# A change to a kernel

A Trainium2 kernel in raw Bass. Each change is traced through the code before it is run; then its result is given, and at the end why.

## The inputs

From the reference program:

~~~python
D_MODEL = 1024
BATCH = 1
SEQ = 128
DEPTH = 2
DEC_BATCH = 1
DEC_SEQ = 512
PAST_LEN = 128
GRID_W = 64
D_MIX = D_MODEL
D_ATTN = D_MIX // 2
D_CONV = D_MIX - D_ATTN
N_HEADS = 4
HEAD_DIM = D_ATTN // (2 * N_HEADS)
V_DIM = 2 * HEAD_DIM
CONV_W = 3
D_FF = 2816
ROPE_BASE = 10000.0
EPS = 1e-6
Q_BLOCK = 128
N_MOD = 6
D_IN = 3 * D_ATTN + 3 * D_CONV
SPLITS = (D_ATTN, 2 * D_ATTN, 3 * D_ATTN, 3 * D_ATTN + D_CONV, 3 * D_ATTN + 2 * D_CONV)
kernel_name = 'hybrid_diffattn_shortconv_dit_step'
_drawn_inputs = setup_inputs
def setup_inputs(seed: int = 0) -> dict:
    key = jax.random.key(seed)
    ks = jax.random.split(key, 24)
    f32 = jnp.float32
    nrm = lambda k, shape, s: jax.random.normal(k, shape, f32) * s
    return {
        'x_prompt': nrm(ks[0], (BATCH, SEQ, D_MODEL), 1.0),
        'x_sample': nrm(ks[1], (DEC_BATCH, DEC_SEQ, D_MODEL), 1.0),
        'cache_k': nrm(ks[2], (DEC_BATCH, DEPTH, PAST_LEN, N_HEADS, 2, HEAD_DIM), 1.0),
        'cache_v': nrm(ks[3], (DEC_BATCH, DEPTH, PAST_LEN, N_HEADS, V_DIM), 1.0),
        'c': nrm(ks[4], (DEC_BATCH, D_MODEL), 1.0),
        'c_ctx': nrm(ks[5], (D_MODEL,), 1.0),
        'w_mod': nrm(ks[6], (DEPTH, D_MODEL, N_MOD * D_MODEL), D_MODEL ** -0.5),
        'b_mod': nrm(ks[7], (DEPTH, N_MOD * D_MODEL), 0.02),
        'norm1_g': 1.0 + nrm(ks[8], (DEPTH, D_MODEL), 0.02),
        'w_in': nrm(ks[9], (DEPTH, D_MODEL, D_IN), D_MODEL ** -0.5),
        'q_norm_g': 1.0 + nrm(ks[10], (DEPTH, HEAD_DIM), 0.02),
        'k_norm_g': 1.0 + nrm(ks[11], (DEPTH, HEAD_DIM), 0.02),
        'lambda_q1': nrm(ks[12], (DEPTH, HEAD_DIM), 0.1),
        'lambda_k1': nrm(ks[13], (DEPTH, HEAD_DIM), 0.1),
        'lambda_q2': nrm(ks[14], (DEPTH, HEAD_DIM), 0.1),
        'lambda_k2': nrm(ks[15], (DEPTH, HEAD_DIM), 0.1),
        'subln_g': 1.0 + nrm(ks[16], (DEPTH, V_DIM), 0.02),
        'conv_w': nrm(ks[17], (DEPTH, CONV_W, D_CONV), CONV_W ** -0.5),
        'conv_norm_g': 1.0 + nrm(ks[18], (DEPTH, D_CONV), 0.02),
        'w_out': nrm(ks[19], (DEPTH, D_MIX, D_MODEL), D_MIX ** -0.5),
        'norm2_g': 1.0 + nrm(ks[20], (DEPTH, D_MODEL), 0.02),
        'w_up': nrm(ks[21], (DEPTH, D_MODEL, 2 * D_FF), D_MODEL ** -0.5),
        'ffn_conv_w': nrm(ks[22], (DEPTH, CONV_W, 2 * D_FF), CONV_W ** -0.5),
        'w_down': nrm(ks[23], (DEPTH, D_FF, D_MODEL), D_FF ** -0.5),
    }
def setup_inputs(seed=0):
    import zlib
    import numpy as np
    out = dict(_drawn_inputs(seed))
    spreads = {}
    factors = {'norm1_g': 2.932,
     'q_norm_g': 8.0,
     'lambda_q1': 3.171,
     'lambda_q2': 4.166,
     'lambda_k2': 5.615,
     'subln_g': 6.35,
     'conv_norm_g': 5.401,
     'norm2_g': 3.163}
    for name, (base, spread) in spreads.items():
        noise = np.random.default_rng([zlib.crc32(name.encode()), seed]).standard_normal(out[name].shape)
        drawn = base * np.exp(spread * noise) if base else spread * noise
        out[name] = __import__('jax').numpy.asarray(drawn.astype(out[name].dtype))
    for name, factor in factors.items():
        out[name] = (out[name] * factor).astype(out[name].dtype)
    return out
~~~

## The kernel

This version passes the check below. Parts that the changes do not touch are left out, as marked.

~~~python
import math
from contextlib import ExitStack
import concourse.bass as bass
import numpy as np
from concourse import mybir
F32 = mybir.dt.float32
F32R = mybir.dt.float32r
ALU = mybir.AluOpType
ACT = mybir.ActivationFunctionType
AX = mybir.AxisListType
ds = bass.ds
P = 128
D = 1024
KT = D // P
DEPTH = 2
SEQ, DEC, PAST = 128, 512, 128
NH, HD, VD = 4, 64, 128
# ... lines 18 to 22 left out
SCALE = HD ** -0.5
T = 644
HALF = T // 2
C_PROMPT, C_SAMPLE = 1, 130
TOK_TILES = [C_PROMPT] + [C_SAMPLE + P * i for i in range(DEC // P)]
NT = len(TOK_TILES)
# ... lines 29 to 33 left out
B_SUM, C_SUM = 6, 400
N_KEY = PAST + DEC
TILE_SEQ = [0] + [1] * (DEC // P)
K_PROMPT, K_PAST, K_SAMPLE = 0, SEQ, SEQ + PAST
UC = 256
SLOT = KT * UC
# ... lines 40 to 44 left out
N_SPLIT = 54
SPLIT_SLOT = N_SPLIT // 2
# ... lines 47 to 53 stand in the diff
LAG = 3
QUAD = 32
# ... lines 56 to 78 left out
V_BMOD, V_N1, V_N2, V_CONV, V_CNG, V_SUB, V_FFN = 0, 48, 56, 64, 76, 80, 128
V_FT = 2 * FF // P
V_N = V_FFN + 3 * V_FT
ROUNDS = NH * NT
HALVES = 24
N_SMALL = 15
YT_BANKS = [2, 3, 6, 7, 0, 1, 4, 5, 2, 3]
# ... lines 86 to 93 stand in the diff
                norm2_g, w_up, ffn_conv_w, w_down, ident_in, rope_in, y_prompt, y_sample, new_k, new_v):
    ctx = ExitStack()
    with ctx:
        def sb(name, shape, dt=F32, scope=None):
            return (scope or ctx).enter_context(nc.sbuf_tensor(name, shape, dt))
# ... lines 99 to 107 stand in the diff
        rms5 = sb("rms5", [P, NT])
        ssq = sb("ssq", [P, T])
        sq = sb("sq", [P, T])
        diag = sq
        tmp = sb("tmp", [P, 2, T])
        ident = sb("ident", [P, P])
        ones = sb("ones", [P, P])
        junk = sb("junk", [P, VD])
# ... lines 116 to 130 stand in the diff
        mx = sb("mx", [P, 2, 2])
        nbias = sb("nbias", [P, 2, 2])
        sums = sb("sums", [P, 2, 2])
        rec = sb("rec", [P, 2, 2])
# ... lines 135 to 149 left out
        xin = sb("xin", [P, NT, D], scope=stage)
# ... lines 151 to 165 left out
        crow = sb("crow", [P, P], scope=setup)
# ... lines 167 to 170 left out
        ps = ctx.enter_context(nc.psum_tensor("ps", [P, 8, 512], F32))
        scores = ps[:, 2:5, :].rearrange("p b n -> p (b n)")
        probsT = ps[:, 5:7, :].rearrange("p b n -> p (b n)")
        tmp_t = tmp[:, :, :].rearrange("p a n -> p (a n)")[:, 0:KT * P].rearrange("p (k n) -> p k n", n=P)
        tmp_h = tmp[:, :, :].rearrange("p a (b n) -> p (a b) n", n=HALF)
# ... lines 176 to 181 stand in the diff
        mod_used = sem("mod_used")
        row_read, modT_full, mod_ready = sem("row_read"), sem("modT_full"), sem("mod_ready")
        c_in, small_in, ffn_in, x_in, kv_in, out_done = (
            sem(s) for s in ("c_in", "small_in", "ffn_in", "x_in", "kv_in", "out_done"))
        bank3_first = sem("bank3_first")
        sq_added, y_out = sem("sq_added"), sem("y_out")
        const_ready, silu_c, setup_full, setup_read = (sem("const_ready"), sem("silu_c"), sem("setup_full"),
                                                       sem("setup_read"))
        lam_ready, lam_exp, cT_ready = sem("lam_ready"), sem("lam_exp"), sem("cT_ready")
        xT_full, xT_read = sem("xT_full"), sem("xT_read")
        x_ready, sq_ready, ssq_ready = sem("x_ready"), sem("sq_ready"), sem("ssq_ready")
        stat_full, rms_ready = sem("stat_full"), sem("rms_ready")
        sum_ready = sem("sum_ready")
        diag_ready, rb_full = sem("diag_ready"), sem("rb_full")
        tmp_ready, hh_ready, h_ready = sem("tmp_ready"), sem("hh_ready"), sem("h_ready")
        qkv_full, qkv_read, qsq_ready, qsum_ready, qrms_ready, qk_ready, qkT_full, qkT_read, v_ready = (
            sem(s) for s in ("qkv_full", "qkv_read", "qsq_ready", "qsum_ready", "qrms_ready", "qk_ready",
                             "qkT_full", "qkT_read", "v_ready"))
        nk_out = sem("nk_out")
        conv_full, cg_read, xb_read = sem("conv_full"), sem("cg_read"), sem("xb_read")
        qk_full, max_ready, exp_done, a_ready, aT_full, aT_ready, pv_full, o_read = (
            sem(s) for s in ("qk_full", "max_ready", "exp_done", "a_ready", "aT_full", "aT_ready", "pv_full",
                             "o_read"))
        orms_ready, on_ready, oT_full, oT_hi, oT_read, mix_ready = (
            sem(s) for s in ("orms_ready", "on_ready", "oT_full", "oT_hi", "oT_read", "mix_ready"))
        out_full = sem("out_full")
        up_read, taps_ready, silu_ready, gm_ready, gh_ready, g_ready = (
            sem(s) for s in ("up_read", "taps_ready", "silu_ready", "gm_ready", "gh_ready", "g_ready"))
        dn_read = sem("dn_read")
        yT_full, yT_read = sem("yT_full"), sem("yT_read")
        block = ctx.enter_context(nc.Block())
        def done(l, n):
# ... lines 214 to 219 stand in the diff
        w_out_v = w_out.rearrange("l (t p) n -> p (l t) n", p=P)
        w_up_v = w_up.rearrange("l (t p) n -> p (l t) n", p=P)
        w_down_v = w_down.rearrange("l (t p) n -> p (l t) n", p=P)
        w_mod_v = w_mod.rearrange("l (t p) n -> p (l t) n", p=P)
        @block.sync
        def _(sp):
            def load(b, src, t0, tiles, cols, width):
                hf = tiles // 2
                dst = raw[:, b, 0:tiles * width].rearrange("p (t n) -> p t n", n=width)
# ... lines 229 to 240 stand in the diff
                def free_of_mod(k):
                    sp.wait_ge(mod_used, l * MOD_LAYER + (MOD_PRE + k))
                def split_unit(n):
                    if n < C_U + 6:
                        if n < C_U:
                            col = n * UC
                        else:
                            pair, kind = divmod(n - C_U, 3)
                            col = 3 * D_ATTN + D_CONV * (1, 2, 0)[kind] + pair * UC
                        load(n % 2, w_in_v, l * KT, KT, col, UC)
                    else:
                        load(n % 2, w_out_v, l * KT, KT, (n - O_U) * UC, UC)
                def up_unit(b, j):
                    dst = raw[:, b, :].rearrange("p (s t n) -> p s t n", s=2, n=P)
                    for s in range(2):
                        sp.dma_start(dst[:, s, :, :], w_up_v[:, ds(l * KT, KT), ds(s * FF + j * P, P)]
                                     ).then_inc(raw_full[b], 16)
# ... lines 258 to 266 stand in the diff
                    kind, n = ORDER[l][r]
                    if kind == "mod":
# ... lines 269 to 280 left out
                for i in range(0, CHUNKS[0] // 2 - 2):
                    for b in range(2):
                        sp.wait_ge(split_full[b], l * SPLIT_SLOT + ((UP_U[0] + 2) // 2 + 2) + i)
# ... lines 284 to 309 left out
            for j in range(2 * NT):
                kh, t = divmod(j, NT)
                sp.wait_ge(yT_read, j + 1)
                dst = y_prompt[0] if t == 0 else y_sample[0, (t - 1) * P:t * P, :]
# ... lines 314 to 316 left out
        def _(pool):
# ... lines 318 to 321 left out
            for l in range(DEPTH):
                pool.wait_ge(stat_full, 3 * l + 1)
                pool.dma_start(kc[:, :], ck[:, ds(l, 1), :].rearrange("p a n -> p (a n)")).then_inc(kv_in, 16)
                pool.dma_start(v[:, 1, :], cv[:, ds(l, 1), :].rearrange("p a n -> p (a n)")).then_inc(kv_in, 16)
                pool.wait_ge(qk_ready, 2 * NT * l + NT + 1)
                pool.dma_start(nk[:, ds(l, 1), :].rearrange("p a n -> p (a n)"), qn[:, 0, :]).then_inc(nk_out, 16)
                pool.wait_ge(v_ready, NT * l + 1)
                pool.dma_start(nv[:, ds(l, 1), :].rearrange("p a n -> p (a n)"), v[:, 0, :]).then_inc(out_done, 16)
# ... lines 330 to 334 left out
        def _(pe):
            mm = nc.tensor.matmul
            def gemm(out, b, kt, width, col, mov_hi, mov_lo):
                wh = w_hi[:, b, 0:kt * width].rearrange("p (t n) -> p t n", n=width)
                wl = w_lo[:, b, 0:kt * width].rearrange("p (t n) -> p t n", n=width)
                for k in range(kt):
                    mm(out, wh[:, k, col:col + P], mov_hi(k), start=k == 0, stop=False)
                    mm(out, wh[:, k, col:col + P], mov_lo(k), start=False, stop=False)
# ... lines 343 to 355 stand in the diff
                        ins = mm(ps[QUAD * q:QUAD * (q + 1), mod_bank(l, h), u * UC:(u + 1) * UC], cT[:, k, :],
                                 wu[:, k, :], start=part == 0, stop=part == 1)
                ins.then_inc(mod_used, 1)
            def mod_turn(l, h):
                if l is None:
                    pe.wait_ge(row_read, h + 1)
                else:
                    pe.wait_ge(row_read, MOD_LAYER_G * l + h + (MOD_PRE_G + 1))
                for t in range(4):
                    ins = nc.tensor.transpose(ps[:, mod_bank(l, h), t * P:(t + 1) * P],
                                              mod_row[:, t * P:(t + 1) * P], ident[:, :])
                ins.then_inc(modT_full, 1)
            def stat(l, which):
                pe.wait_ge(ssq_ready, 3 * l + (1 + which))
                for last, part in enumerate((ssq, sq)):
                    if last and which != 1:
                        pe.wait_ge(sq_ready, 16 * l + KT * (1 + which // 2))
                    for t in range(NT):
                        c0 = C_SUM + NT * last + t
                        ins = mm(ps[:, B_SUM, c0:c0 + 1], part[:, TOK_TILES[t]:TOK_TILES[t] + P], ones[:, 0:1],
                                 start=True, stop=True)
                ins.then_inc(stat_full, 1)
            def spread(l, which):
                for t, off, n, h, p0 in TILE_CUTS:
                    if off == 0:
                        pe.wait_ge(diag_ready, 3 * NT * l + (NT * which + t + 1))
                    ins = mm(ps[:, B_RMS[which][h], p0:p0 + n], ones[:, :], diag[:, t * P + off:t * P + off + n],
                             start=True, stop=True)
                    if off + n == P:
                        ins.then_inc(rb_full, 1)
            pe.sem_inc(unit_done[0], 1)
# ... lines 387 to 393 stand in the diff
                    if k >= 3:
                        pe.wait_ge(xT_read, k - 2)
                    for t in range(4):
                        ins = nc.tensor.transpose(ps[:, bank, t * P:(t + 1) * P], xin[:, 1 + t, k * P:(k + 1) * P],
                                                  ident[:, :])
# ... lines 399 to 436 stand in the diff
                    wl = w_lo[:, b, :].rearrange("p (t n) -> p t n", n=UC)
                    out = ps[:, t, c0:c0 + UC]
# ... lines 439 to 722 left out
        def _(act):
            A = nc.scalar.activation
            def rows(l, h):
                act.wait_ge(mod_used, 2 * h + 2 if l is None else MOD_LAYER * l + (MOD_PRE + 2 * h + 2))
                if l is None and h:
                    act.wait_ge(modT_full, h)
                A(mod_row[:, :], ps[:, mod_bank(l, h), :], ACT.Copy).then_inc(row_read, 1)
            act.wait_ge(const_ready, 1)
# ... lines 731 to 738 stand in the diff
            small = [(rope[:, :, :, :], rope_in)]
            for src, r0, n in ((b_mod, V_BMOD, 48), (norm1_g, V_N1, KT), (norm2_g, V_N2, KT),
                               (conv_norm_g, V_CNG, 4), (subln_g, V_SUB, 1)):
# ... lines 742 to 748 left out
            for dst, src in small:
                act.dma_start(dst, src).then_inc(small_in, 16)
            for l in range(DEPTH):
# ... lines 752 to 787 stand in the diff
                                             TILE_SEQ[t])], 0)
                        if t == 3 and k == 3:
                            rows(l, 0)
                def qk_copy(n):
                    bank = 5 if n == 0 else 5 + (n - 1) % NT % 2
                    if n == 0:
                        dst = kT[:, :, K_PAST:K_PAST + P]
                    elif n <= NT:
                        dst = qT[:, :, (n - 1) * P:n * P]
                    else:
                        t = n - 1 - NT
                        c0 = K_PROMPT if t == 0 else K_SAMPLE + (t - 1) * P
                        dst = kT[:, :, c0:c0 + P]
                    act.wait_ge(qkT_full, 11 * l + (n + 1))
                    A(dst, ps[:, bank, :].rearrange("p (s n) -> p s n", n=P), ACT.Copy).then_inc(qkT_read, 1)
# ... lines 803 to 840 left out
                for i in range(HALVES):
# ... lines 842 to 856 left out
                    if i < ROUNDS:
# ... lines 858 to 862 left out
                        for s in range(2):
                            ins = A(probs[:, i % 2, s, 0:w], scores[:, s * N_KEY:s * N_KEY + w], ACT.Exp,
                                    bias=nbias[:, i % 2, s:s + 1], scale=SCALE,
                                    accum_out=sums[:, i % 2, s:s + 1])
                        ins.then_inc(exp_done, 1)
                    if 2 <= i < ROUNDS + 2:
# ... lines 869 to 873 left out
                        if r == ROUNDS - 1:
                            act.drain()
                            A(ssq_o[:, :], ssq_o[:, :], ACT.Sqrt, bias=eps[:, :], scale=1.0 / VD
                              ).then_inc(orms_ready, 1)
                for t in range(NT):
# ... lines 879 to 885 stand in the diff
                for h in range(2):
                    for k in range(4):
# ... lines 888 to 892 left out
                def square(k, i=None):
                    act.wait_ge(x_ready, at(16 * l + (KT + k + 1), i, 2))
                    kx = at(k % KT * T, i, 2 * T)
                    A(sq[:, :], xf[:, ds(kx, T)] if i is not None else xf[:, kx:kx + T], ACT.Square
                      ).then_inc(sq_ready, 1)
# ... lines 898 to 913 left out
                def up_post(c, b, i, j, nxt_size):
# ... lines 915 to 920 left out
                    A(ub[:, :, :].rearrange("p s (h n) -> p (s h) n", h=2), both, ACT.Copy)
# ... lines 922 to 928 stand in the diff
                    act.wait_ge(taps_ready, at(22 * l + (gate + 1), i, 2))
                    A(cen[:, 0, :], cen[:, 0, :], ACT.Silu).then_inc(silu_ready, 1)
                    act.wait_ge(gm_ready, at(22 * l + (gate + 1), i, 2))
                    A(g_hi[:, j * T:(j + 1) * T] if i is None else g_hi[:, ds(i * (2 * T) + j * T, T)],
                      gt[:, :], ACT.Copy).then_inc(gh_ready, 1)
# ... lines 934 to 956 left out
            for j in range(2 * NT):
                act.wait_ge(yT_full, j + 1)
                kh, t = divmod(j, NT)
                A(xin[:, t, kh * 512:(kh + 1) * 512], ps[:, YT_BANKS[j], :], ACT.Copy).then_inc(yT_read, 1)
        @block.vector
        def _(dve):
            V = nc.vector
            def mod_post(l, h):
                dve.wait_ge(modT_full, h + 1 if l is None else MOD_LAYER_G * l + (MOD_PRE_G + h + 1))
                vec = h // 2 if l is None else (h // 2 + 2) % NMOD
                c0 = vec * KT + 4 * (h % 2)
# ... lines 968 to 974 stand in the diff
                V.tensor_reduce(half, ps[:, mod_bank(l, h), :].rearrange("p (t q m) -> p t m q", q=4, m=QUAD)[
                    :, :, 0:2, :], axis=AX.X, op=ALU.add)
                dve.drain()
                V.tensor_tensor(half, half, bias.unsqueeze(2).broadcast_to([P, 4, 2]), ALU.add
                                ).then_inc(mod_ready, 1)
            V.memset(crow[:, :], 0.0)
            dve.drain()
# ... lines 982 to 986 left out
            dve.drain()
            dve.sem_inc(const_ready, 1)
            for b in range(2):
                dve.sem_inc(split_full[b], 1)
# ... lines 991 to 1008 stand in the diff
            dve.wait_ge(setup_full, 4)
            V.tensor_copy(lamb[:, :, :, :].rearrange("p a l n -> p (a l n)"), ps[:, 4, :]).then_inc(setup_read, 1)
            dve.wait_ge(setup_full, 5)
            V.tensor_copy(qkg[:, :, :, :].rearrange("p a l n -> p (a l n)"), ps[:, 5, 0:256]
                          ).then_inc(setup_read, 1)
            dve.drain()
# ... lines 1015 to 1020 left out
            dve.drain()
            V.tensor_reduce(lam_s[:, :], lamp[:, :, :, :].rearrange("p a l n -> p (a l) n"), axis=AX.X, op=ALU.add
                            ).then_inc(lam_ready, 1)
            dve.wait_ge(lam_exp, 1)
            V.tensor_tensor(neglam[:, :], lam_s[:, DEPTH:2 * DEPTH], lam_s[:, 0:DEPTH], ALU.subtract)
            dve.drain()
            for l in range(DEPTH):
# ... lines 1028 to 1074 stand in the diff
                    for i in range(KT + LAG):
                        if i < KT:
                            if i >= count:
                                dve.drain()
# ... lines 1079 to 1084 left out
                        if i >= LAG:
                            k = i - LAG
                            dve.wait_ge(hh_ready, NORMED * l + (base + k + 1))
                            for c, m, p0, s, h, ph in segs:
                                ins = V.scalar_tensor_tensor(
                                    out=h_lo[:, k, c:c + m], in0=slots[:, k % count, p0:p0 + m],
                                    scalar=modv[:, vec, k, s:s + 1], in1=h_hi[:, k, c:c + m].bitcast(F32),
# ... lines 1092 to 1111 stand in the diff
                            return ap.rearrange("p (a m n) -> p a m n", m=2, n=16)[:, :, m, :]
                        V.tensor_tensor(member(rope_q[:, a, 1, :, :].rearrange("p t n -> p (t n)"), m),
# ... lines 1114 to 1122 left out
                for p in range(3):
# ... lines 1124 to 1126 left out
                    for t in range(NT if p < 2 else 0):
# ... lines 1128 to 1138 left out
                        dve.drain()
                        V.tensor_tensor(groups(q), groups(q),
                                        st8[:, n % 2, :].unsqueeze(2).broadcast_to([P, 8, HD]), ALU.mult)
                        dve.drain()
                        if t < NT - 1:
# ... lines 1144 to 1150 stand in the diff
                                        rope_q[:, p, 0, t - 1, :].unsqueeze(1).broadcast_to([P, 8, HD]), ALU.mult)
                        for m in range(2):
# ... lines 1153 to 1157 left out
                        dve.drain()
                        V.tensor_tensor(qn[:, t, :], rt[:, 0, :], rt[:, 1, :], ALU.add).then_inc(qk_ready, 1)
# ... lines 1160 to 1162 left out
                for i in range(HALVES):
                    unit, tile, h = i // 4, (i % 4) // 2, i % 2
                    pair, kind = divmod(unit, 3)
                    if 1 <= i < ROUNDS + 1:
                        r = (i - 1) % 2
                        w = P if (i - 1) % NT == 0 else N_KEY
# ... lines 1169 to 1175 stand in the diff
                                               scalar=rec[:, r, 1:2], in1=probs[:, r, 0, 0:w], op0=ALU.mult,
                                               op1=ALU.add).then_inc(a_ready, 1)
                    if i == ROUNDS + 2:
                        dve.wait_ge(orms_ready, l + 1)
                        V.reciprocal(ssq_o[:, :], ssq_o[:, :])
                        dve.drain()
                        V.tensor_tensor(o[:, :, :], o[:, :, :],
                                        ssq_o[:, :].unsqueeze(2).broadcast_to([P, ROUNDS, VD]),
                                        ALU.mult).then_inc(on_ready, 1)
# ... lines 1185 to 1191 left out
                    if kind == 1:
                        dve.wait_ge(cg_read, 8 * l + (4 * pair + i % 4 + 1))
                        V.tensor_tensor(z[:, cols], ps[:, h, 0:HALF], z[:, cols], ALU.mult).then_inc(xb_read, 1)
# ... lines 1195 to 1201 stand in the diff
                                dve.drain()
                                V.scalar_tensor_tensor(out=tap[:, tile, 1:T - 1], in0=z[:, off:off + T - 2],
                                                       scalar=cw(j), in1=tap[:, tile, 1:T - 1], op0=ALU.mult,
                                                       op1=ALU.add)
                            dve.drain()
                    elif kind == 2:
# ... lines 1208 to 1210 left out
                        if h:
                            dve.drain()
                            if k == 0:
                                V.tensor_tensor(ssq[:, :], y[:, k, :], y[:, k, :], ALU.mult)
                            else:
                                ins = V.tensor_tensor(sq[:, :], y[:, k, :], y[:, k, :], ALU.mult)
                                if k == 3:
                                    ins.then_inc(ssq_ready, 1)
                                dve.drain()
                                if k < 3:
                                    V.tensor_tensor(ssq[:, :], ssq[:, :], sq[:, :], ALU.add)
                                    dve.drain()
                    if i < ROUNDS:
# ... lines 1224 to 1227 left out
                        dve.drain()
                        V.tensor_scalar(nbias[:, i % 2, :], mx[:, i % 2, :], -SCALE, None, ALU.mult
                                        ).then_inc(max_ready, 1)
                    if i % 4 == 0 and unit:
                        split_lo(C_U + unit + 1)
                for t in range(NT):
                    c0 = TOK_TILES[t]
# ... lines 1235 to 1241 stand in the diff
                        reciprocals(1)
                split_lo(C_U + 7)
                for h in range(2):
                    dve.wait_ge(rb_full, 3 * NT * l + (NT + (NT if h else 3)))
                    segs = [(c0, n, p0) for c0, n, hf, p0, s in PIECES if hf == h]
                    for i in range(4 + LAG):
# ... lines 1248 to 1254 stand in the diff
                        if i >= LAG:
                            k = i - LAG
# ... lines 1257 to 1261 left out
                    dve.drain()
# ... lines 1263 to 1302 left out
                def up_post(c, b, i, j, nxt_size):
# ... lines 1304 to 1307 left out
                    for tap_i, off in ((0, 0), (2, 2)):
                        for s in range(2):
# ... lines 1310 to 1316 stand in the diff
                    ins.then_inc(taps_ready, 1)
                    if i is None:
                        split_lo(n + 2, i, nxt_size)
                    dve.wait_ge(silu_ready, at(22 * l + (gate + 1), i, 2))
                    V.tensor_tensor(gt[:, :], cen[:, 0, :], cen[:, 1, :], ALU.mult).then_inc(gm_ready, 1)
                    dve.wait_ge(gh_ready, at(22 * l + (gate + 1), i, 2))
                    dst, hi = ((g_lo[:, j * T:(j + 1) * T], g_hi[:, j * T:(j + 1) * T]) if i is None else
                               (g_lo[:, ds(i * (2 * T) + j * T, T)], g_hi[:, ds(i * (2 * T) + j * T, T)]))
                    V.tensor_tensor(dst, gt[:, :], hi.bitcast(F32), ALU.subtract).then_inc(g_ready, 1)
# ... lines 1326 to 1384 left out
~~~

## The check

Each version is built for the chip and then run in the instruction-level simulator with its race detector on. The run must end, and the outputs must be finite and agree with the reference within bounds. A version can fail by a data race, a semaphore race, a deadlock, NaN or inf, wrong values, a read of memory that it has not written, or a refusal by the build. The simulator fills memory that was never written with NaN and refuses most reads of bytes that still belong to an earlier tile. The race detector takes semaphore waits and drains, with what follows from them, as order. Queue order serves between TensorE's matmuls and transposes, except in the row-tile case below; on another engine it does not order a compute instruction's write after an earlier compute instruction's read, whatever the distance. It also counts as data races, when nothing orders them, two engines on one PSUM bank and 32-partition quadrant, reads included; two matmuls from different row tiles of one tiling mode into one bank and quadrant; and two Pool instructions in which different Q7 cores both read or both write the same 16 partitions, the cores being counted from each operand's start partition. A wait on an engine's compute instruction covers its earlier compute instructions. Most reads of SBUF or PSUM bytes last written under another tensor's name are refused, padding included.

## Change 1, to the kernel above

~~~diff
--- before.py
+++ after.py
@@ -47,7 +47,7 @@
 MOD_PRE = 8
 MOD_LAYER = 24
 RAW_SLOT = (N_SPLIT + MOD_LAYER) // 2
-RAW_PRE = MOD_PRE // 2
+RAW_PRE = 0
 MOD_PRE_G, MOD_LAYER_G = MOD_PRE // 2, MOD_LAYER // 2
 NORM1, MIXN, NORM2 = NT * KT, 2 * 4, 2 * KT
 NORMED = NORM1 + MIXN + NORM2
@@ -86,8 +86,9 @@
 YT_WAITS = {0: 4, 4: 7, NT: KT}
 OT_BANKS = [2, 3, 4, 0, 1]
 MOD_BANK = 7
+PRE_BANKS = [7, 0, 1, 2]
 def mod_bank(l, h):
-    return MOD_BANK - (h % 2) if l is None else MOD_BANK
+    return PRE_BANKS[h] if l is None else MOD_BANK
 LAM_INIT = [0.8 - 0.6 * math.exp(-0.3 * i) for i in range(DEPTH)]
 def hybrid_step(nc, x_prompt, x_sample, cache_k, cache_v, c_sample, c_ctx, w_mod, b_mod, norm1_g, w_in, q_norm_g,
                 k_norm_g, lambda_q1, lambda_k1, lambda_q2, lambda_k2, subln_g, conv_w, conv_norm_g, w_out,
@@ -99,9 +100,14 @@
         def sem(name):
             return ctx.enter_context(nc.semaphore(name))
         x = sb("x", [P, KT, T])
+        early = ExitStack()
+        pre_h = sb("pre_h", [P, MOD_PRE // 2, SLOT], scope=early)
+        early.close()
         h_hi = sb("h_hi", [P, KT, T], F32R)
         h_lo = sb("h_lo", [P, KT, T], F32R)
         raw = sb("raw", [P, 2, SLOT])
+        pre_w = sb("pre_w", [P, MOD_PRE // 2, SLOT], scope=early)
+        early.close()
         w_hi = sb("w_hi", [P, 2, SLOT], F32R)
         w_lo = sb("w_lo", [P, 2, SLOT], F32R)
         aT = sb("aT", [P, N_KEY])
@@ -116,15 +122,12 @@
         rope = sb("rope", [P, 2, 4, HD])
         rope_q = sb("rope_q", [P, 2, 2, 4, HD])
         vecs = sb("vecs", [P, DEPTH, V_N])
-        vl = sb("vl", [P, V_N])
         modv = sb("modv", [P, NMOD, KT, 2])
         gain = sb("gain", [P, KT, 2])
         cT = sb("cT", [P, KT, QUAD])
         mod_row = sb("mod_row", [P, 2 * UC])
         qkg = sb("qkg", [P, 2, DEPTH, HD])
-        qkg_l = sb("qkg_l", [P, 2, HD])
         neglam = sb("neglam", [P, DEPTH])
-        neglam_l = sb("neglam_l", [P, 1])
         lam_s = sb("lam_s", [P, 4])
         eps = sb("eps", [P, 1])
         st8 = sb("st8", [P, 2, 8])
@@ -176,6 +179,7 @@
         xf = x[:, :, :].rearrange("p t n -> p (t n)")
         mf = modv[:, :, :, :].rearrange("p v t s -> p (v t s)")
         raw_full = [sem("raw_full0"), sem("raw_full1")]
+        pre_full = [sem("pre_full%d" % u) for u in range(MOD_PRE)]
         hi_done = [sem("hi_done0"), sem("hi_done1")]
         split_full = [sem("split_full0"), sem("split_full1")]
         unit_done = [sem("unit_done0"), sem("unit_done1")]
@@ -214,6 +218,8 @@
             return 1 + l * SPLIT_SLOT + n // 2 + 1
         def usable(l, n):
             return l * SPLIT_SLOT + n // 2 + 2
+        def pre_unit(u):
+            return pre_w[:, u, :] if u < MOD_PRE // 2 else pre_h[:, u - MOD_PRE // 2, :]
         def landed(l, r):
             return 32 * (RAW_PRE + 1) + l * (32 * RAW_SLOT) + 32 * (r // 2)
         w_in_v = w_in.rearrange("l (t p) n -> p (l t) n", p=P)
@@ -229,12 +235,21 @@
                 for s in range(2):
                     sp.dma_start(dst[:, s * hf:(s + 1) * hf, :],
                                  src[:, ds(t0 + s * hf, hf), ds(cols, width)]).then_inc(raw_full[b], 16)
-            for u in range(MOD_PRE):
-                if u >= 2:
-                    sp.wait_ge(mod_used, u - 1)
-                load(u % 2, w_mod_v, 0, KT, u * UC, UC)
-            sp.wait_ge(mod_used, MOD_PRE - 1)
+            def pre_load(u):
+                dst = pre_unit(u).rearrange("p (t n) -> p t n", n=UC)
+                for s in range(2):
+                    sp.dma_start(dst[:, s * 4:(s + 1) * 4, :], w_mod_v[:, s * 4:(s + 1) * 4, u * UC:(u + 1) * UC]
+                                 ).then_inc(pre_full[u], 16)
+            sp.dma_start(xin[:, 0, :], x_prompt[0]).then_inc(x_in, 16)
+            sp.dma_start(xin[:, 1:NT, :], x_sample[0].rearrange("(t p) n -> p t n", p=P)).then_inc(x_in, 16)
+            for u in range(4):
+                pre_load(u)
             load(0, w_in_v, 0, KT, 0, UC)
+            for u in range(4, 6):
+                pre_load(u)
+            load(1, w_in_v, 0, KT, UC, UC)
+            for u in range(6, MOD_PRE):
+                pre_load(u)
             for l in range(DEPTH):
                 def free_of_split(n):
                     sp.wait_ge(split_full[n % 2], usable(l, n))
@@ -258,9 +273,9 @@
                 def mod_unit(j, slot):
                     layer, unit = (l, j + 8) if j < 16 else (l + 1, j - 16)
                     load(slot, w_mod_v, layer * KT, KT, unit * UC, UC)
-                sp.wait_ge(mod_used, l * MOD_LAYER + MOD_PRE)
-                sp.wait_ge(split_full[1], l * SPLIT_SLOT + 1)
-                split_unit(1)
+                if l:
+                    sp.wait_ge(split_full[1], l * SPLIT_SLOT + 1)
+                    split_unit(1)
                 for r in range(2, len(ORDER[l])):
                     before, j = ORDER[l][r - 2]
                     free_of_split(j) if before == "split" else free_of_mod(j + 1)
@@ -343,13 +358,14 @@
                     ins = mm(out, wl[:, k, col:col + P], mov_hi(k), start=False, stop=k == kt - 1)
                 return ins
             def mod_sum(l, h, u, b, landed_at):
-                pe.wait_ge(raw_full[b], landed_at)
-                if u == 0:
-                    if l is not None:
+                if l is None:
+                    pe.wait_ge(pre_full[2 * h + u], 32)
+                    wu = pre_unit(2 * h + u).rearrange("p (t n) -> p t n", n=UC)
+                else:
+                    pe.wait_ge(raw_full[b], landed_at)
+                    wu = raw[:, b, :].rearrange("p (t n) -> p t n", n=UC)
+                    if u == 0:
                         pe.wait_ge(mod_ready, MOD_LAYER_G * l + h + MOD_PRE_G)
-                    elif h > 1:
-                        pe.wait_ge(mod_ready, h - 1)
-                wu = raw[:, b, :].rearrange("p (t n) -> p t n", n=UC)
                 for part in range(2):
                     for q in range(4):
                         k = 4 * part + q
@@ -387,7 +403,7 @@
             pe.sem_inc(unit_done[1], 1)
             def pre_sum(h):
                 for u in range(2):
-                    mod_sum(None, h, u, u, 32 * (h + 1))
+                    mod_sum(None, h, u, None, None)
             def x_sample(ks):
                 for k in ks:
                     bank = (2 + k) % 5
@@ -399,38 +415,38 @@
                     ins.then_inc(xT_full, 1)
             pe.wait_ge(c_in, 48)
             pe.wait_ge(silu_c, 1)
-            nc.tensor.transpose(ps[:, 0, 0:P], crow[:, :], ident[:, :]).then_inc(setup_full, 1)
-            pe.wait_ge(cT_ready, 1)
-            pre_sum(0)
+            nc.tensor.transpose(ps[:, 7, 0:P], crow[:, :], ident[:, :]).then_inc(setup_full, 1)
             pe.wait_ge(x_in, 32)
-            pe.wait_ge(setup_read, 1)
             for j in range(2):
                 for t in range(4):
                     ins = nc.tensor.transpose(ps[:, j, t * P:(t + 1) * P],
                                               xin[:, 0, (4 * j + t) * P:(4 * j + t + 1) * P], ident[:, :])
                 ins.then_inc(xT_full, 1)
+            x_sample(range(0, KT))
+            pe.wait_ge(cT_ready, 1)
+            pre_sum(0)
             mod_turn(None, 0)
-            pre_sum(1)
             pe.wait_ge(small_in, 16 * N_SMALL)
             pe.wait_ge(ffn_in, 64)
+            pe.wait_ge(xT_read, 2 + KT)
             for l in range(DEPTH):
                 for r in range(3):
                     ins = nc.tensor.transpose(ps[:, 2 + l, r * P:(r + 1) * P], vrow[:, l, r, :], ident[:, :])
                 ins.then_inc(setup_full, 1)
             mm(ps[:, 4, :], ones[0:1, :], brow[0:1, 0:512], start=True, stop=True).then_inc(setup_full, 1)
             mm(ps[:, 5, 0:256], ones[0:1, :], brow[0:1, 512:768], start=True, stop=True).then_inc(setup_full, 1)
+            pre_sum(1)
             mod_turn(None, 1)
             pe.wait_ge(setup_read, 5)
-            x_sample(range(0, 3))
-            pre_sum(2)
-            x_sample(range(3, 5))
-            mod_turn(None, 2)
-            x_sample(range(5, KT))
-            pre_sum(3)
-            mod_turn(None, 3)
+            stat(0, 0)
+            spread(0, 0)
+            for h in range(2, 4):
+                pre_sum(h)
+                mod_turn(None, h)
             for l in range(DEPTH):
-                stat(l, 0)
-                spread(l, 0)
+                if l:
+                    stat(l, 0)
+                    spread(l, 0)
                 def qkv_unit(b, t, c0, signal, follow=False):
                     col = TOK_TILES[t]
                     wh = w_hi[:, b, :].rearrange("p (t n) -> p t n", n=UC)
@@ -731,8 +747,6 @@
             act.dma_start(crow[0:KT, :], c_ctx.rearrange("(t n) -> t n", n=P)).then_inc(c_in, 16)
             act.dma_start(crow[KT:2 * KT, :], c_sample.rearrange("b (t n) -> (b t) n", n=P)).then_inc(c_in, 16)
             act.dma_start(ident[:, :], ident_in).then_inc(c_in, 16)
-            act.dma_start(xin[:, 0, :], x_prompt[0]).then_inc(x_in, 16)
-            act.dma_start(xin[:, 1:NT, :], x_sample[0].rearrange("(t p) n -> p t n", p=P)).then_inc(x_in, 16)
             act.wait_ge(c_in, 48)
             A(crow[:, :], crow[:, :], ACT.Silu).then_inc(silu_c, 1)
             act.wait_ge(const_ready, 2)
@@ -752,36 +766,42 @@
                 fr = ffn_conv_w[l].rearrange("w (t n) -> (w t) n", n=P)
                 act.dma_start(vrow[:, l, 1, :], fr[0:P, :]).then_inc(ffn_in, 16)
                 act.dma_start(vrow[0:3 * V_FT - P, l, 2, :], fr[P:3 * V_FT, :]).then_inc(ffn_in, 16)
-            for h in range(2):
-                rows(None, h)
-            act.wait_ge(lam_ready, 1)
-            A(lam_s[:, :], lam_s[:, :], ACT.Exp).then_inc(lam_exp, 1)
             for k in range(KT):
-                if k in (2, 5):
-                    rows(None, 2 + k // 5)
                 act.wait_ge(xT_read, k + 3)
                 if 2 <= k < KT - 1:
                     act.wait_ge(sq_added, k - 1)
                 A(sq[:, :] if k == KT - 1 else tmp[:, k % 2, :], x[:, k, :], ACT.Square).then_inc(sq_ready, 1)
+            rows(None, 0)
+            act.wait_ge(lam_ready, 1)
+            A(lam_s[:, :], lam_s[:, :], ACT.Exp).then_inc(lam_exp, 1)
+            rows(None, 1)
+            def rms_of(l, which, scale):
+                act.wait_ge(sum_ready, 3 * l + (1 + which))
+                A(rms5[:, :], rms5[:, :], ACT.Sqrt, bias=eps[:, :], scale=scale).then_inc(rms_ready, 1)
+            rms_of(0, 0, 1.0 / D)
             def split_hi_of(l, n, i=None, size=SLOT):
                 b = n % 2
                 act.wait_ge(raw_full[b], at(landed(l, raw_of(l, n)), i, 32))
                 act.wait_ge(unit_done[b], at(l * SPLIT_SLOT + (n // 2 + 1), i))
                 A(w_hi[:, b, 0:size], raw[:, b, 0:size], ACT.Copy).then_inc(hi_done[b], 1)
+            act.wait_ge(mod_used, MOD_PRE // 2)
             split_hi_of(0, 0)
+            rows(None, 2)
+            split_hi_of(0, 1)
+            rows(None, 3)
             for l in range(DEPTH):
                 def split_hi(n, i=None, size=SLOT):
                     split_hi_of(l, n, i, size)
                 def rms(which, scale):
-                    act.wait_ge(sum_ready, 3 * l + (1 + which))
-                    A(rms5[:, :], rms5[:, :], ACT.Sqrt, bias=eps[:, :], scale=scale).then_inc(rms_ready, 1)
+                    rms_of(l, which, scale)
                 def norm_hi(base, k, dst_src, vec):
                     act.wait_ge(tmp_ready, NORMED * l + (base + k + 1))
                     for dst, src, s in dst_src:
                         ins = A(dst, src, ACT.Identity, bias=modv[:, vec, k, s:s + 1])
                     ins.then_inc(hh_ready, 1)
-                rms(0, 1.0 / D)
-                split_hi(1)
+                if l:
+                    rms(0, 1.0 / D)
+                    split_hi(1)
                 for t in range(NT):
                     for k in range(KT):
                         norm_hi(t * KT, k, [(h_hi[:, k, TOK_TILES[t]:TOK_TILES[t] + P], tmp_t[:, k, :],
@@ -879,7 +899,7 @@
                     c0 = TOK_TILES[t]
                     act.wait_ge(oT_full, NT * l + (t + 1))
                     A(h_hi[:, 0:4, c0:c0 + P], ps[:, OT_BANKS[t], :].rearrange("p (s n) -> p s n", n=P), ACT.Copy,
-                      scale=vl[:, V_SUB:V_SUB + 1]).then_inc(oT_hi, 1)
+                      scale=vecs[:, l, V_SUB:V_SUB + 1]).then_inc(oT_hi, 1)
                     if t == 2:
                         rms(1, 1.0 / D_CONV)
                 split_hi(C_U + 7)
@@ -922,7 +942,7 @@
                     for s in range(2):
                         w = V_FFN + V_FT + s * (V_FT // 2) + gate
                         ins = A(cen[:, s, :].rearrange("p (h n) -> p h n", h=2), both[:, 2 * s:2 * s + 2, :],
-                                ACT.Copy, scale=vl[:, w:w + 1] if i is None else vl[:, ds(i * 2 + w, 1)])
+                                ACT.Copy, scale=vecs[:, l, w:w + 1] if i is None else vecs[:, l, ds(i * 2 + w, 1)])
                     ins.then_inc(up_read, 1)
                     if i is None:
                         split_hi(n + 2, i, nxt_size)
@@ -968,7 +988,7 @@
                 if l is None:
                     bias = vecs[:, 0, V_BMOD + c0:V_BMOD + c0 + 4]
                 elif h < 8:
-                    bias = vl[:, V_BMOD + c0:V_BMOD + c0 + 4]
+                    bias = vecs[:, l, V_BMOD + c0:V_BMOD + c0 + 4]
                 else:
                     bias = vecs[:, l + 1, V_BMOD + c0:V_BMOD + c0 + 4]
                 half = modv[:, vec, 4 * (h % 2):4 * (h % 2) + 4, :]
@@ -991,18 +1011,30 @@
             dve.sem_inc(up_read, 2)
             dve.sem_inc(dn_read, 2)
             dve.sem_inc(x_ready, KT)
-            for buf in (x, h_hi, h_lo):
-                for a, e in ((0, 1), (C_SAMPLE - 1, C_SAMPLE), (T - 2, T)):
-                    V.memset(buf[:, :, a:e] if buf is x else buf[:, :, a:e].bitcast(F32), 0.0)
+            for a, e in ((0, 1), (C_SAMPLE - 1, C_SAMPLE), (T - 2, T)):
+                V.memset(x[:, :, a:e], 0.0)
+            V.memset(ssq[:, :], 0.0)
             dve.wait_ge(setup_full, 1)
             V.tensor_copy(cT[:, :, 0:2].rearrange("p t s -> p s t"),
-                          ps[:, 0, 0:2 * KT].rearrange("p (s t) -> p s t", s=2)).then_inc(setup_read, 1)
+                          ps[:, 7, 0:2 * KT].rearrange("p (s t) -> p s t", s=2)).then_inc(setup_read, 1)
             dve.drain()
             dve.sem_inc(cT_ready, 1)
             for j in range(2):
                 dve.wait_ge(xT_full, j + 1)
                 V.tensor_copy(x[:, 4 * j:4 * j + 4, C_PROMPT:C_PROMPT + SEQ],
                               ps[:, j, :].rearrange("p (t n) -> p t n", n=P)).then_inc(xT_read, 1)
+            def x_copies(ks):
+                for k in ks:
+                    dve.wait_ge(xT_full, k + 3)
+                    V.tensor_copy(x[:, k, C_SAMPLE:C_SAMPLE + DEC], ps[:, (2 + k) % 5, :]).then_inc(xT_read, 1)
+            def x_squares(ks):
+                for k in ks:
+                    dve.wait_ge(sq_ready, k + 1)
+                    dve.drain()
+                    V.tensor_tensor(ssq[:, :], ssq[:, :], tmp[:, k % 2, :], ALU.add).then_inc(
+                        ssq_ready if k == KT - 2 else sq_added, 1)
+            x_copies(range(0, KT))
+            x_squares(range(0, KT - 1))
             for l in range(DEPTH):
                 dve.wait_ge(setup_full, 2 + l)
                 V.tensor_copy(vecs[:, l, :], ps[:, 2 + l, 0:V_N]).then_inc(setup_read, 1)
@@ -1028,47 +1060,38 @@
                 V.tensor_scalar(neglam[:, l:l + 1], neglam[:, l:l + 1], -LAM_INIT[l], None, ALU.add)
             for h in range(2):
                 mod_post(None, h)
-            V.memset(ssq[:, :], 0.0)
-            def x_copies(ks):
-                for k in ks:
-                    dve.wait_ge(xT_full, k + 3)
-                    V.tensor_copy(x[:, k, C_SAMPLE:C_SAMPLE + DEC], ps[:, (2 + k) % 5, :]).then_inc(xT_read, 1)
-            def x_squares(ks):
-                for k in ks:
-                    dve.wait_ge(sq_ready, k + 1)
-                    dve.drain()
-                    V.tensor_tensor(ssq[:, :], ssq[:, :], tmp[:, k % 2, :], ALU.add).then_inc(
-                        ssq_ready if k == KT - 2 else sq_added, 1)
-            x_copies(range(0, 5))
-            mod_post(None, 2)
-            x_copies(range(5, KT))
-            x_squares(range(0, 3))
-            x_squares(range(3, 5))
-            mod_post(None, 3)
-            x_squares(range(5, KT - 1))
+            def reciprocals_of(l, which):
+                dve.wait_ge(stat_full, 3 * l + (1 + which))
+                V.tensor_reduce(rms5[:, :], ps[:, B_SUM, C_SUM:C_SUM + 2 * NT].rearrange(
+                    "p (a t) -> p t a", a=2), axis=AX.X, op=ALU.add).then_inc(sum_ready, 1)
+                dve.wait_ge(rms_ready, 3 * l + (1 + which))
+                V.reciprocal(rms5[:, :], rms5[:, :])
+                dve.drain()
+                for t in range(NT):
+                    V.tensor_scalar(diag[:, t * P:(t + 1) * P], ident[:, :], rms5[:, t:t + 1], None, ALU.mult
+                                    ).then_inc(diag_ready, 1)
+            reciprocals_of(0, 0)
             def split_lo_of(l, n, i=None, size=SLOT):
                 b = n % 2
                 dve.wait_ge(hi_done[b], at(l * SPLIT_SLOT + (n // 2 + 1), i))
                 V.tensor_tensor(w_lo[:, b, 0:size], raw[:, b, 0:size], w_hi[:, b, 0:size].bitcast(F32),
                                 ALU.subtract).then_inc(split_full[b], 1)
             split_lo_of(0, 0)
+            mod_post(None, 2)
+            split_lo_of(0, 1)
+            mod_post(None, 3)
+            for buf in (h_hi, h_lo):
+                for a, e in ((0, 1), (C_SAMPLE - 1, C_SAMPLE), (T - 2, T)):
+                    V.memset(buf[:, :, a:e].bitcast(F32), 0.0)
             for l in range(DEPTH):
                 def split_lo(n, i=None, size=SLOT):
                     split_lo_of(l, n, i, size)
                 def gains(vec, gain_col):
                     V.scalar_tensor_tensor(out=gain[:, :, :], in0=modv[:, vec + 1, :, :], scalar=1.0,
-                                           in1=vl[:, gain_col:gain_col + KT].unsqueeze(2).broadcast_to([P, KT, 2]),
+                                           in1=vecs[:, l, gain_col:gain_col + KT].unsqueeze(2).broadcast_to([P, KT, 2]),
                                            op0=ALU.add, op1=ALU.mult)
                 def reciprocals(which):
-                    dve.wait_ge(stat_full, 3 * l + (1 + which))
-                    V.tensor_reduce(rms5[:, :], ps[:, B_SUM, C_SUM:C_SUM + 2 * NT].rearrange(
-                        "p (a t) -> p t a", a=2), axis=AX.X, op=ALU.add).then_inc(sum_ready, 1)
-                    dve.wait_ge(rms_ready, 3 * l + (1 + which))
-                    V.reciprocal(rms5[:, :], rms5[:, :])
-                    dve.drain()
-                    for t in range(NT):
-                        V.tensor_scalar(diag[:, t * P:(t + 1) * P], ident[:, :], rms5[:, t:t + 1], None, ALU.mult
-                                        ).then_inc(diag_ready, 1)
+                    reciprocals_of(l, which)
                 def norm_part(which, vec, base, t, slots, segs):
                     dve.wait_ge(rb_full, 3 * NT * l + (NT * which + t + 1))
                     count = slots.shape[1]
@@ -1092,20 +1115,17 @@
                                     op0=ALU.add, op1=ALU.subtract)
                             ins.then_inc(h_ready, 1)
                     dve.drain()
-                V.tensor_copy(vl[:, :], vecs[:, :, :].rearrange("p l n -> p (l n)")[:, ds(l * V_N, V_N)])
-                V.tensor_copy(qkg_l[:, :, :], qkg[:, :, ds(l, 1), :].rearrange("p a l n -> p a (l n)"))
-                V.tensor_copy(neglam_l[:, :], neglam[:, ds(l, 1)])
-                dve.drain()
                 gains(0, V_N1)
-                reciprocals(0)
-                split_lo(1)
+                if l:
+                    reciprocals(0)
+                    split_lo(1)
                 for t in range(NT):
                     norm_part(0, 0, t * KT, 2 if t < 2 else 4, tmp_t, [(TOK_TILES[t] + off, n, off, TILE_SEQ[t], h, p0)
                                                        for tile, off, n, h, p0 in TILE_CUTS if tile == t])
                     if t == 3:
                         mod_post(l, 0)
                 for a in range(2):
-                    g4 = qkg_l[:, a, :].unsqueeze(1).broadcast_to([P, 4, HD])
+                    g4 = qkg[:, a, l, :].unsqueeze(1).broadcast_to([P, 4, HD])
                     V.tensor_tensor(rope_q[:, a, 0, :, :], rope[:, 0, :, :], g4, ALU.mult)
                     for m in range(2):
                         def member(ap, m):
@@ -1144,7 +1164,7 @@
                             group_sums(n + 1)
                         if t == 0:
                             V.tensor_tensor(groups(qn[:, 0, :]), groups(q),
-                                            qkg_l[:, p, :].unsqueeze(1).broadcast_to([P, 8, HD]), ALU.mult
+                                            qkg[:, p, l, :].unsqueeze(1).broadcast_to([P, 8, HD]), ALU.mult
                                             ).then_inc(qk_ready, 1)
                             continue
                         V.tensor_tensor(groups(rt[:, 0, :]), groups(q),
@@ -1169,7 +1189,7 @@
                         dve.wait_ge(exp_done, ROUNDS * l + i)
                         V.reciprocal(rec[:, r, :], sums[:, r, :])
                         dve.drain()
-                        V.tensor_tensor(rec[:, r, 1:2], rec[:, r, 1:2], neglam_l[:, :], ALU.mult)
+                        V.tensor_tensor(rec[:, r, 1:2], rec[:, r, 1:2], neglam[:, l:l + 1], ALU.mult)
                         V.tensor_scalar(probs[:, r, 0, 0:w], probs[:, r, 0, 0:w], rec[:, r, 0:1], None, ALU.mult)
                         dve.drain()
                         V.scalar_tensor_tensor(out=probs[:, r, 0, 0:w], in0=probs[:, r, 1, 0:w],
@@ -1195,7 +1215,7 @@
                         if h:
                             def cw(j):
                                 w = V_CONV + 4 * j + 2 * pair + tile
-                                return vl[:, w:w + 1]
+                                return vecs[:, l, w:w + 1]
                             dve.drain()
                             V.tensor_scalar(tap[:, tile, :], z, cw(1), None, ALU.mult)
                             for j, off in ((0, 0), (2, 2)):
@@ -1235,7 +1255,7 @@
                     dve.wait_ge(oT_hi, NT * l + (t + 1))
                     V.scalar_tensor_tensor(out=h_lo[:, 0:4, c0:c0 + P],
                                            in0=ps[:, OT_BANKS[t], :].rearrange("p (s n) -> p s n", n=P),
-                                           scalar=vl[:, V_SUB:V_SUB + 1],
+                                           scalar=vecs[:, l, V_SUB:V_SUB + 1],
                                            in1=h_hi[:, 0:4, c0:c0 + P].bitcast(F32),
                                            op0=ALU.mult, op1=ALU.subtract).then_inc(oT_read, 1)
                     if t == 2:
@@ -1248,7 +1268,7 @@
                         if i < 4:
                             for c0, n, p0 in segs:
                                 ins = V.scalar_tensor_tensor(out=tmp_h[:, i, p0:p0 + n], in0=y[:, i, c0:c0 + n],
-                                                             scalar=vl[:, V_CNG + i:V_CNG + i + 1],
+                                                             scalar=vecs[:, l, V_CNG + i:V_CNG + i + 1],
                                                              in1=ps[:, B_RMS[1][h], p0:p0 + n],
                                                              op0=ALU.mult, op1=ALU.mult)
                             ins.then_inc(tmp_ready, 1)
@@ -1310,7 +1330,7 @@
                             w = V_FFN + tap_i * V_FT + s * (V_FT // 2) + gate
                             ins = V.scalar_tensor_tensor(
                                 out=cen[:, s, 1:T - 1], in0=ub[:, s, off:off + T - 2],
-                                scalar=vl[:, w:w + 1] if i is None else vl[:, ds(i * 2 + w, 1)],
+                                scalar=vecs[:, l, w:w + 1] if i is None else vecs[:, l, ds(i * 2 + w, 1)],
                                 in1=cen[:, s, 1:T - 1], op0=ALU.mult, op1=ALU.add)
                         if tap_i == 0:
                             dve.drain()
~~~

### Trace

**Step 1. The hunks in order.**
- `RAW_PRE` goes from 4 to 0, which shifts every `landed` value.
- `PRE_BANKS = [7, 0, 1, 2]` replaces banks 7 and 6 for the pre units.
- `pre_h` and `pre_w` are allocated in `early` and closed at once. `h_hi`/`h_lo` and `w_hi`/`w_lo` then take the bytes.
- `vl`, `qkg_l` and `neglam_l` go. Readers now use `vecs[:, l]`, `qkg[:, a, l]` and `neglam[:, l:l+1]`.
- Eight `pre_full` semaphores and `pre_unit` are added.
- SP issues the xin loads, eight pre loads and w_in units 0 and 1. The `mod_used` waits there go, and unit 1 is reissued only for `l` > 0.
- `mod_sum` waits on `pre_full` and drops its `mod_ready` wait for pre units.
- PE moves the crow transpose to bank 7, runs the x transposes first, and puts stat/spread of layer 0 before pre sums 2 and 3.
- ACT takes squares first, then rows, Exp, `rms_of(0, 0)`, and two splits between rows.
- DVE moves x copies and squares forward and hoists `reciprocals_of(0, 0)` and both `split_lo_of` calls. The h memsets follow `mod_post(None, 3)`. The copies into `vl` and their `dve.drain()` go.

**Step 2. Overlaid SBUF.** SLOT is 2048 floats, 8192 B. `pre_w` has 4 slots, 32768 B. `w_hi` and `w_lo` are 16384 B each, so units 0, 1 lie under `w_hi` and 2, 3 under `w_lo`. `pre_h` is 32768 B against 2 x 20608 = 41216 B for `h_hi` and `h_lo`, so `raw` is not touched. Could `w_hi` be written before PE has read the pre units? ACT has `act.wait_ge(mod_used, MOD_PRE // 2)`, value 4, reached after units 0 to 3. DVE writes `w_lo` after `hi_done`. The h memsets follow `mod_post(None, 3)`, which waits `modT_full` 4, after unit 7 was consumed. ACT writes `h_hi` after `tmp_ready`, later still. The overlays are ordered.

**Step 3. Raw slots.** `landed(0, 0)` = 32 and `landed(0, 1)` = 32. Each slot gets one `load` of 2 x 16, so both are met. At r = 2, SP waits `split_full[0]` >= 2, which is the initial 1 plus `split_lo_of(0, 0)`. At l = 1 it waits `split_full[1]` >= 28, which is 1 + 27. The removed `mod_used` 32 would matter only if a mod unit were slot 1's last occupant. The printed loop after ORDER waits on `split_full`, so splits likely come last. The lines that finish the layer are left out.

**Step 4. x banks.** Banks for k = 0..7 are 2, 3, 4, 0, 1, 2, 3, 4. At k = 3, `xT_read` >= 1 frees bank 0. At k = 5, value 3 frees bank 2. At k = 7, value 5 frees bank 4. Later `pe.wait_ge(xT_read, 2 + KT)`, value 10, frees all five before setup writes 2, 3, 4 and pre sum 1 writes bank 0. Bank 7 holds the crow transpose, and `cT_ready` follows DVE's drained copy.

**Step 5. Remaining PSUM reuse.** Pre sum 2 writes bank 1, already read. Pre sum 3 writes bank 2, whose `vecs` copy is covered by `setup_read` 5. The first mod sum of layer 0 in bank 7 needs `mod_ready` >= 4. The qkv products in banks 0 to 4 need `h_ready`, which DVE gives after all four `mod_post` calls. `B_RMS` is left out, so its banks cannot be named. Stat's bank 6 no longer carries a pre row.

**Step 6. Possible deadlock.** ACT k = 2 waits `sq_added` 1 and k = 6 waits 5. DVE raises it for k = 0..5 and then `ssq_ready` at 6. `rows(None, 0)` needs `mod_used` 2, given by pre sum 0. `lam_ready` needs `setup_full` 5, which PE gives before pre sum 1. DVE waits `lam_exp` and then `modT_full` 1 and 2. Stat gives `stat_full` 1, DVE `sum_ready` 1, ACT `rms_ready` 1, DVE five `diag_ready`, and PE spreads. Then ACT waits `mod_used` 4, splits, and takes rows 2 (`mod_used` 6) and rows 3 (8). Nothing cycles.

**Step 7. Squares on DVE.** The memset of `ssq` is followed by copies, then `dve.drain()` before each add. The tmp slot for k + 2 waits for the add of k. `sq` is written at k = 7, stat waits `sq_ready` 8, and `diag` is written after `stat_full`. Each pair has an order.

**Step 8. What the removed drain held.** `mod_post(None, 3)` ends with `V.tensor_tensor(half, half, bias...)`, where `half` is modv[:, 1, 4:8, :] (vec = 3 // 2 = 1). It has no drain after it. Next come six memsets of `h_hi`/`h_lo`, also without one. At l = 0 the next DVE instruction is `gains(0, V_N1)`, which reads `in0=modv[:, vec + 1, :, :]`, that is modv[:, 1]. Formerly `x_squares(range(5, KT - 1))` brought drains after `mod_post(None, 3)`, and the `vl` block had its own `dve.drain()`. Is there now a wait between them? There is none: no `wait_ge` stands from the tail of `mod_post` to `gains`. This is a read after write on one DVE queue. The Trainium skill's VectorE page says the hardware's automatic pipeline flush does not make such a read safe and asks for a semaphore or an intervening op. The six memsets might hide it on silicon, but the check takes only waits and drains as order.

**Step 9. The output of `gains`.** Before, `reciprocals(0)` stood after `gains` and contained `dve.drain()` between the reciprocal and the diag writes, so `gain` was covered. Now that call runs only `if l:`. At l = 0 `gains` is followed at once by `norm_part(0, ...)`. It opens with `dve.wait_ge(rb_full, 3)`, which PE raises from `diag_ready`, incremented before `gains` was issued, so the wait does not cover it. In the loop, `dve.drain()` runs only if `i >= count`, with count 8 for `tmp_t`, so not at i = 0. The lines that use `gain` there are left out, though `gain` has no other evident purpose. This is a second unordered pair, with no instruction in between.

**Step 10. Other sliced operands.** `vecs[:, l, w:w + 1]` and `neglam[:, l:l + 1]` are [P, 1] fp32, which DVE and ACT may take. `vecs` and `neglam` were written well before drains. `vecs[:, l, ds(i * 2 + w, 1)]` keeps the earlier form with a constant offset.

**Step 11. Weighing.** The overlays, banks and semaphore counts hold. The unordered modv write and read around `gains`, certain on every schedule since both sit on DVE with no drain or wait, is met first, and the `gain` read follows. The forecast is a data race reported at the start of layer 0.

Verdict before the run: it fails with a data race (chance of passing: 10 in 100).

### Result

The version failed with a data race.

~~~text
RaceCondition: Single-core race (core 0)
READ(modv) without proper synchronization with prior op WRITE(modv) which is DVE instruction #55, but this READ is only synchronized with DVE instructions through #54.
Prior Instruction I-14200 : DVE TensorTensor out=[dt.float32@modv_set+24:[[96, 128], [1, 8]]] in=[dt.float32@modv_set+24:[[96, 128], [1, 8]], dt.float32@vecs_set+12:[[520, 128], [1, 4], [0, 2]]] op=AluOpType.add  update:S[mod_ready]++1
Current Instruction I-14207 : DVE TensorScalarPtr out=[dt.float32@gain_set:[[16, 128], [1, 16]]] in=[dt.float32@modv_set+16:[[96, 128], [1, 16]], 1, dt.float32@vecs_set+48:[[520, 128], [1, 8], [0, 2]]] op0=AluOpType.add reverse0=False op1=AluOpType.mult reverse1=False apply_transpose=False is_tensor_scalar_addr=False is_scalar_tensor_tensor=True is_tensor_tensor_scan=False negate_second_output=False 
~~~

## Trying a fix

Step 8 found this fault: DVE #55 is the `mod_ready` add of `mod_post(None, 3)`, and `gains(0, V_N1)` reads its `modv` bytes, covered only through #54. Step 9's unordered `gain` read comes next. A DVE drain is needed on each side of `gains`.

~~~diff
--- before.py
+++ after.py
@@ -1116,5 +1116,7 @@
                             ins.then_inc(h_ready, 1)
                     dve.drain()
+                dve.drain()
                 gains(0, V_N1)
+                dve.drain()
                 if l:
                     reciprocals(0)
~~~

The first drain completes the `modv` add before `gains`; the second completes the `gain` write before `norm_part`. Neither waits on another engine, changes a semaphore count or takes SBUF, so no deadlock or space trouble is added. The first also restores, for layer 1, the drain removed with the `vl` copies. The remaining risk is a second fault in left-out lines, such as the `B_RMS` banks, the scopes of the setup tensors or the end of `ORDER`. A pass is more likely than not. Chance of passing: 77 in 100.

The patched version passed the check.

The run confirms the drain before `gains(0, V_N1)` for the reported pair, in the simulator only; the patched version was not run on a chip. The drain after it was not tested alone, and its reader of `gain` is in left-out lines. The patch cures the fault and keeps all of the change. For layer 1 the second drain adds order that `reciprocals(0)` already gives. No further printed place shows the slip.

## Why change 1 failed

The rule comes from the check: on DVE, only a drain or a wait orders a read after a write. Before the change, the drains of `x_squares(range(5, KT - 1))` and the one after the `vl` copies ordered the `modv` pair, and the drain inside `reciprocals(0)`, which stood after `gains`, ordered the `gain` write before `norm_part`.

For the reported pair, a chip would likely be unharmed: the Trainium skill's VectorE page measured that one intervening DVE op removes such staleness, though not for this exact pair. For `gain` the effect is not settled.

The trace in hindsight. The forecast was right. Step 8 decided it, by finding the write and the read with no drain or wait between them. Step 9's second pair is not in the message, since the run stopped at the first; the patched version orders it as well. Step 9 rested on left-out lines for the reader of `gain`, step 3 for the end of the layer and step 5 for `B_RMS`. The pass settles the doubts of steps 3 and 5 for the simulator only, since the patched version leaves those parts as they are.

To carry over. When a hoist or a deleted copy block takes drains away from a stretch of VectorE code, list each write before the gap with each later read or write of the same bytes, and each read before it with each later write. For every pair, find a drain between them or a wait that covers the earlier instruction.
